# A change to a kernel

A Trainium2 kernel in Tile. Each change is traced through the code before it is run; then its result is given, and at the end why.

## The inputs

From the reference program:

~~~python
D_MODEL = 1024
BATCH = 1
SEQ = 1024
DEPTH = 1
DEC_BATCH = 8
DEC_SEQ = 4
PAST_LEN = 8192
PAGE_SIZE = 128
RET_HEADS = 4
RET_DK = 128
RET_DV = 128
RET_W = RET_HEADS * RET_DV
RET_CHUNK = 64
HG_HEADS = 4
HG_DK = 128
HG_DV = 128
HG_W = HG_HEADS * HG_DV
HG_CHUNK = 32
MIX_W = RET_W + HG_W
IN_W = 2 * RET_HEADS * RET_DK + 2 * RET_W + 2 * HG_HEADS * HG_DK + 2 * HG_W
N_MEM = 256
XA_HEADS = 4
XA_HD = D_MODEL // XA_HEADS
D_FF = -(-8 * D_MODEL // (3 * 256)) * 256
ROPE_BASE = 10000.0
EPS = 1e-6
kernel_name = 'hymba_retention_hgrn2_memxattn_step'
_first_inputs = setup_inputs
_narrow_inputs = setup_inputs
~~~

The reference program's inputs, by name, type and shape:

~~~text
x_prompt: float32 [1, 1024, 1024]
x_sample: float32 [8, 4, 1024]
mem_prompt: float32 [1, 256, 1024]
state_ret: float32 [1, 8, 4, 128, 128]
state_hgrn: float32 [1, 8, 4, 128, 128]
cache_mem_k: float32 [1, 8, 256, 4, 256]
cache_mem_v: float32 [1, 8, 256, 4, 256]
g_mix: float32 [1, 1024]
w_in: float32 [1, 1024, 4096]
ret_gain: float32 [1, 512]
hg_gain: float32 [1, 512]
hg_lb: float32 [2, 512]
w_out: float32 [1, 1024, 1024]
g_xa: float32 [1, 1024]
g_mem: float32 [1, 1024]
w_xq: float32 [1, 1024, 1024]
w_xk: float32 [1, 1024, 1024]
w_xv: float32 [1, 1024, 1024]
w_xo: float32 [1, 1024, 1024]
g_ffn: float32 [1, 1024]
w_gate: float32 [1, 1024, 2816]
w_up: float32 [1, 1024, 2816]
w_down: float32 [1, 2816, 1024]
g_final: float32 [1024]
~~~

## The kernel

This version passes the check below. Parts that the changes do not touch are left out, as marked.

~~~python
from contextlib import ExitStack
import numpy as np
import concourse.bass as bass
import concourse.tile as tile
from concourse import mybir
F32 = mybir.dt.float32
F32R = mybir.dt.float32r
U8 = mybir.dt.uint8
I32 = mybir.dt.int32
AF = mybir.ActivationFunctionType
ALU = mybir.AluOpType
AX = mybir.AxisListType
PSUM = bass.MemoryType.PSUM
DRAM = bass.MemoryType.DRAM
P = 128
D = 1024
KT = D // P
TP = 1024
TS = 32
T = TP + TS
GS = (slice(0, 384), slice(384, 768), slice(768, T))
# ... lines 22 to 29 stand in the diff
NB = 8
NC = TP // P
DFF = 2816
FT = DFF // P
NMEM = 256
EPS = 1e-6
XA = 6
KTB = 8
VB = 4
KLEAD = 2
PAUSES = {1: 2, 8: 2, 9: 2, 14: 0, 15: 0, 16: 0, 17: 0}
LEAD = 3
LEADW = 3
DVE_L = 672
W1 = 4
HLEVELS = (1, 2, 4, 8, 16)
class Item:
    def __init__(self, src, kt, xs, evac, cols=GS, start=None, end=None, l_eng="pool", k0=0):
        self.src, self.kt, self.xs, self.evac, self.cols = src, kt, xs, evac, cols
        self.start, self.end, self.l_eng, self.k0 = start, end, l_eng, k0
        self.ks = range(kt)
        self.pieces = 2
        self.wide = False
# ... lines 53 to 58 stand in the diff
            self.steps[self.nstep]()
            self.nstep += 1
    def stepwise(self, ks, steps, before=None):
        self.ks, self.steps, self.nstep = ks, steps, 0
        if before:
            before.before_last = self
def hymba_step(tc, a, outs):
    ctx = ExitStack()
    with ctx:
        ctx.enter_context(tc.manual_schedule())
        build(tc, ctx, a, outs)
def build(tc, ctx, a, outs):
# ... lines 71 to 73 left out
    def newpool(name, bufs=1, stack=ctx, **kw):
# ... lines 75 to 78 left out
    wp = newpool("wp", bufs=4)
# ... lines 80 to 83 left out
    ps = newpool("ps", space=PSUM)
    def psum(tag, bufs):
        return ps.tile([P, 512], F32, name=tag, tag=tag, bufs=bufs)
# ... lines 87 to 94 left out
    def tmp(nm):
        return gz.tile([P, GW], F32, name=nm, tag=nm)
# ... lines 97 to 103 left out
    def tick():
        for s in list(sides):
            if next(s, "end") == "end":
                sides.remove(s)
    def drain(*gens):
        todo = list(gens) or list(sides)
        while any(s in sides for s in todo):
# ... lines 111 to 114 left out
    wq = []
    wstate = {"raw": 0, "split": 0}
    raws, splits = {}, {}
    KH = KT // 2
    def halves(n):
        return [slice(lo, min(n, lo + KH)) for lo in range(0, n, KH)]
    def wtile(name, n, dt=F32R):
        return wp.tile([P, n, P], dt, name=name, tag=name)
    def wcol(w, k):
        return w[0][k // KH][:, k % KH], w[1][k // KH][:, k % KH]
    def w_load(src):
        t = wtile("wraw", src.shape[0] // P, F32)
# ... lines 127 to 132 stand in the diff
            raws[i] = []
            src = it.src if isinstance(it.src, tuple) else [it.src[ks.start * P:ks.stop * P] for ks in halves(it.kt)]
            for part in src:
                raws[i].append(w_load(part))
            wstate["raw"] += 1
    def split2(h_, l_, src, e):
# ... lines 139 to 144 stand in the diff
            w = it.dst() if it.dst else None
            splits[i] = ([], [])
            for n_, (ks, raw) in enumerate(zip(halves(it.kt), raws.pop(i))):
                h_, l_ = [t[:, ks] for t in w] if w else [wtile(n, ks.stop - ks.start) for n in ("wh", "wl")]
# ... lines 149 to 154 stand in the diff
        i = 0
        for (lh, ll), (rh, rl) in pairs:
            for l_, r_ in ((lh, rh), (lh, rl), (ll, rh)):
                pe.matmul(out, l_, r_, start=(first and i == 0), stop=(last and i == n - 1), **kw)
                i += 1
    def pairs_of(it, w, c, ks):
        xh, xl = it.xs()
        return [(wcol(w, k), (xh[it.k0 + k][:, c], xl[it.k0 + k][:, c])) for k in ks]
    def group(it, w, g, nxt=False):
        c = it.cols[g]
        pt = (ob if it.wide and g % 2 else mm)()[:, :c.stop - c.start]
        step = -(-it.kt // it.pieces)
        for lo in range(0, it.kt, step):
            end = lo + step >= it.kt
            mms(pt, pairs_of(it, w, c, it.ks[lo:lo + step]), first=(lo == 0), last=end)
            if nxt and lo == 0:
                w_split()
            if end:
                if it.before_last and g == len(it.cols) - 1:
# ... lines 174 to 176 left out
    done = [0]
    def k_outer(it, w):
        banks = [f()[:, :c.stop - c.start] for f, c in zip((mm, ob, ob), it.cols[:it.side_by_side])]
        for n_, k in enumerate(it.ks):
            it.prepare(n_ + LEAD + 1)
            for pt, c in zip(banks, it.cols):
                mms(pt, pairs_of(it, w, c, (k,)), first=(n_ == 0), last=(n_ == it.kt - 1))
            if n_ == it.kt // 2:
                w_split()
            tick()
        for g, pt in enumerate(banks):
            it.evac(pt, g)
            tick()
        for g in range(len(banks), len(it.cols)):
            group(it, w, g)
    def run(items):
        for it in items:
            i = done[0]
            assert wq[i] is it
            if it.start:
                it.start()
            w = splits.pop(i)
            if it.steps:
                k_outer(it, w)
            else:
                for g in range(len(it.cols)):
# ... lines 203 to 205 left out
            if it.steps or len(it.cols) < 2:
                w_raw()
            done[0] += 1
# ... lines 209 to 218 left out
    for n, r in (("g_mix", 8), ("hg_lb", 8), ("g_xa", 8), ("g_mem", 8), ("g_ffn", 8), ("ret_gain", 4), ("hg_gain", 4)):
        gcol[n] = (row, r)
        row += r
    def gain(n, k):
        c = gcol[n][0] + k
        return gains[:, c:c + 1]
    rb = {"t": tp.tile([P, T], F32, name="rbc", tag="rbc", bufs=1)}
    def split_cols(dst, src, c, scale=None):
        xh, xl = dst
        if scale is None:
            act.activation(xh[:, c], src[:, c], AF.Copy)
            for e, cc in ((dve, slice(c.start, c.start + DVE_L)), (pool, slice(c.start + DVE_L, c.stop))):
                e.tensor_tensor(xl[:, cc], src[:, cc], xh[:, cc].bitcast(F32), op=ALU.subtract)
        else:
            act.activation(xh[:, c], src[:, c], AF.Copy, scale=scale)
            dve.scalar_tensor_tensor(xl[:, c], src[:, c], scale, xh[:, c].bitcast(F32), op0=ALU.mult, op1=ALU.subtract)
    def rstd_small(out, ss, n, scale=1.0 / D, eps=EPS):
        rows = out.shape[0]
        t = tp.tile([P, 16], F32, name="rs", tag="rs", bufs=3)
        dve.tensor_scalar(t[:rows, :n], ss, scale, eps, op0=ALU.mult, op1=ALU.add)
# ... lines 239 to 241 left out
    def add_square(acc, x, c, first):
        if first:
            act.activation(acc[:, c], x[:, c], AF.Square)
        else:
            sq = tmp("sg")
            w = c.stop - c.start
            act.activation(sq[:, :w], x[:, c], AF.Square)
            pool.tensor_tensor(acc[:, c], acc[:, c], sq[:, :w], op=ALU.add)
    def rstd_bcast(acc, extra):
        st = sm()
        for i in range(9):
            rows = P if i < 8 else TS
            pe.matmul(st[:rows, i:i + 1], acc[:, i * P:i * P + rows], ones[:, 0:1], start=True, stop=True)
        r = tp.tile([P, 16], F32, name="rr", tag="rr", bufs=2)
        rstd_small(r[:, 0:8], st[:, 0:8], 8)
        rstd_small(r[:TS, 8:9], st[:TS, 8:9], 1)
# ... lines 258 to 273 left out
    xT_d = dr.tile([KT, P, T], F32, name="xT_d")
    x1_d = dr.tile([KT, P, T], F32, name="x1_d")
# ... lines 276 to 279 left out
    cols = hw.tile([P, 4, NH], F32, name="cols")
# ... lines 281 to 289 left out
    X = {"h": [xtile("h", k) for k in range(KT)], "l": [xtile("l", k) for k in range(KT)]}
# ... lines 291 to 297 left out
    def to_tokens(src, dst, parts, scale=None, sscale=None):
        kw = {} if scale is None else {"scale": scale}
        for half in parts:
            if half < 2:
                pt = sm()
                for c in range(4):
                    lo = half * 512 + c * P
                    pe.transpose(pt[:, c * P:(c + 1) * P], src[:, lo:lo + P], ident)
                act.activation(dst[:, half * 512:half * 512 + 512], pt, AF.Copy, **kw)
            else:
                pt = sm()
                pe.transpose(pt[:TS, :P], src[:, TP:T], ident)
                act.activation(dst[:TS, TP:TP + P], pt[:TS, :P], AF.Copy, **({} if sscale is None else {"scale": sscale}))
    def mix(j, q, att, atts, vtok, ktok, dec, decs, s0, s_out_p, s_out_s, eps):
# ... lines 312 to 315 left out
        def states(half):
            u = ub()
            for c in range(4):
                cc = half * 4 + c
                pe.matmul(u[:, c * P:(c + 1) * P], ktok[:, cc * P:(cc + 1) * P], vtok[:, cc * P:(cc + 1) * P], start=True, stop=True)
            for c in range(4):
                cc = half * 4 + c
                if cc == 0:
                    dve.tensor_copy(S[:, 0], u[:, :P])
                else:
                    dve.scalar_tensor_tensor(S[:, cc], S[:, cc - 1], dec(cc), u[:, c * P:(c + 1) * P], op0=ALU.mult, op1=ALU.add)
        def outputs(half):
            po = ob()
            for c in range(4):
                cc = half * 4 + c
                dst = po[:, c * P:(c + 1) * P]
                pe.matmul(dst, att[:, cc * P:(cc + 1) * P], vtok[:, cc * P:(cc + 1) * P], start=True, stop=(cc == 0))
                if cc:
                    pe.matmul(dst, q[:, cc * P:(cc + 1) * P], S[:, cc - 1], start=False, stop=True)
            return po.rearrange("p (c e) -> p c e", c=4)
        def norm1(po, n, rows):
            on = hwt("on", [P, 4, P], bufs=2)
            act.activation(on[:rows, :n], po, AF.Square)
            s_ = tp.tile([P, 4], F32, name="oss", tag="oss", bufs=3)
            dve.tensor_reduce(s_[:rows, :n], on[:rows, :n], axis=AX.X, op=ALU.add)
# ... lines 341 to 375 left out
        for half in range(2):
            vx = hwt("vx", [TS, 4, P])
            dve.tensor_tensor(vx, vtok[:TS, TP:TP + P].unsqueeze(1).to_broadcast([TS, 4, P]),
                              bsel[:, half * 4:half * 4 + 4].unsqueeze(2).to_broadcast([TS, 4, P]), op=ALU.mult)
            if half == 0:
# ... lines 381 to 384 left out
            if half == 0:
                back(ns[0], 1, TS, TP)
            for i in range(4):
                b = half * 4 + i
# ... lines 389 to 391 left out
    def hgrn_chain(h, t):
# ... lines 393 to 401 left out
        for half in range(2):
# ... lines 403 to 416 left out
        while n <= 64:
# ... lines 418 to 421 left out
            bc = 64 // n
# ... lines 423 to 485 left out
        for half in range(2):
# ... lines 487 to 518 left out
        return Item(w_in(col), KT, xs, ev, start=start, end=end)
    def hgrn_items(h):
# ... lines 521 to 542 left out
        order = [iq, if_, iv, ig] if h == 0 else [ig, iq, if_, iv]
        order[-1].end = lambda: (drain_heads(), side(hgrn_chain(h, t)))
# ... lines 545 to 569 left out
    for it in mix_items[:3]:
        it.l_eng = "both"
    wq += mix_items
# ... lines 573 to 583 left out
        src = a[n] if n == "hg_lb" else a[n][0:1]
# ... lines 585 to 612 left out
    xraw = [act_tile(k) for k in range(KT)]
# ... lines 614 to 616 left out
    def x_unit(g, k):
# ... lines 618 to 623 left out
        act.activation(X["h"][k][:, c], pt, AF.Copy, scale=gain("g_mix", k))
        if k % 2:
            act.activation(xraw[k][:, c], pt, AF.Copy)
        else:
            dve.tensor_copy(xraw[k][:, c], pt)
        dve.scalar_tensor_tensor(X["l"][k][:, c], pt, gain("g_mix", k), X["h"][k][:, c].bitcast(F32), op0=ALU.mult, op1=ALU.subtract)
    def x_squares(i, rows):
        if i % 2:
            act.activation(junk[0][:rows], xt[i][:rows], AF.Square, accum_out=ss[:rows, i:i + 1])
# ... lines 633 to 641 left out
    def lower_bound():
# ... lines 643 to 645 left out
        dve.tensor_tensor(lw[:, 1], lb0, lw[:, 0], op=ALU.subtract)
        dve.tensor_tensor(lw[:, 2], lb1, lw[:, 0], op=ALU.subtract)
        act.activation(lw[:, 1:3], lw[:, 1:3], AF.Exp)
        act.activation(lw[:, 0, 0:1], ones[:, 0:1], AF.Sigmoid)
        dve.tensor_tensor(lw[:, 3], lw[:, 1], lw[:, 2], op=ALU.add)
        dve.reciprocal(lw[:, 3], lw[:, 3])
        dve.tensor_tensor(lower, lw[:, 1], lw[:, 3], op=ALU.mult)
        dve.tensor_scalar(oml, lower, -1.0, 1.0, op0=ALU.mult, op1=ALU.add)
    put_gains(0)
    lower_bound()
    xunits = [(g, k) for g in GO for k in range(KT)]
# ... lines 657 to 660 left out
    for n in ("g_xa", "g_mem", "g_ffn", "ret_gain", "hg_gain"):
        load_gain(n)
    first = mix_items[:2]
    w_first = []
    for it in first:
        it.start()
    banks = None
    def first_mms(j, g, k):
        mms(banks[j], pairs_of(first[j], w_first[j], GS[g], (k,)), first=(k == 0), last=(k == KT - 1))
    for n_, (g, k) in enumerate(xunits):
        if n_ + AHEAD < len(xunits):
            x_unit(*xunits[n_ + AHEAD])
        if k == 0:
            banks = [mm()[:, :width(g)] for _ in first]
        if n_ == 0:
            w_first.append(splits.pop(0))
        first_mms(0, g, k)
        if n_ < W1:
            if n_ == W1 - 1:
                w_split()
                w_first.append(splits.pop(1))
        elif g != GO[-1]:
            for k_ in range(k + 1) if n_ == W1 else (k,):
# ... lines 684 to 686 left out
        if k == 3 and g != GO[-1]:
            for i, rows in tiles_of(GO[GO.index(g) + 1]):
                x_squares(i, rows)
        if n_ == 1:
            for i, rows in tiles_of(g):
                x_squares(i, rows)
        if n_ == KT - 1:
            put_gains(1)
        if k == KT - 1:
            first[0].evac(banks[0], g)
            if g == GO[-1]:
                w_split()
                for k_ in range(KT):
                    first_mms(1, g, k_)
            first[1].evac(banks[1], g)
        if n_ == KT:
# ... lines 703 to 707 left out
    done[0] = 2
# ... lines 709 to 711 left out
    for t, n in ((ret_m, "c_ret_m"), (ret_ms, "c_ret_ms"), (cols, "c_cols"), (rope[0], "c_cos"), (rope[1], "c_sin")):
# ... lines 713 to 720 left out
    def mem_load():
# ... lines 722 to 724 left out
        for c in range(2):
            for i in range(2):
# ... lines 727 to 734 left out
                act.activation(mtok, mtok, AF.Square, accum_out=mss[:, 2 * c + i:2 * c + i + 1])
                yield
        dve.tensor_tensor(mss[:, 0:2], mss[:, 0:2], mss[:, 2:4], op=ALU.add)
# ... lines 738 to 750 left out
    def mem_split_k(k):
        src = kvs["mT"][k // 4][:, k % 4]
        h_, l_ = kvs["memh"][k // 4][:, k % 4], kvs["meml"][k // 4][:, k % 4]
        act.activation(h_, src, AF.Copy, scale=gain("g_mem", k))
        dve.scalar_tensor_tensor(l_, src, gain("g_mem", k), h_.bitcast(F32), op0=ALU.mult, op1=ALU.subtract)
    def k32(m):
        return kvs["k32"][m // 4][:, m % 4]
    def kv_proj_item(wname, m, is_k, l_eng):
        def ev(pt, g):
            if is_k:
                t32 = k32(m)
            else:
                t32 = tmp("sg")[:, :NMEM]
            dve.tensor_tensor(t32, pt, kvs["rbm"][:, :NMEM], op=ALU.mult)
            def rest():
# ... lines 766 to 769 left out
                st = tmp("z")[:, :NMEM]
                act.activation(st, tt, AF.Copy)
                ms = slice(m * P, (m + 1) * P)
                if not is_k:
                    for i in range(2):
                        act.activation(kvs["vh"][i][:, ms], tt[:, i * P:(i + 1) * P], AF.Copy)
                        dve.tensor_tensor(kvs["vl"][i][:, ms], tt[:, i * P:(i + 1) * P], kvs["vh"][i][:, ms].bitcast(F32), op=ALU.subtract)
                out = mk_o if is_k else mv_o
                yield
                sp.dma_start(out[0, 0].rearrange("(i p) h d -> p i (h d)", p=P)[:, :, ms], st.rearrange("p (i e) -> p i e", i=2))
# ... lines 780 to 783 left out
            if m == 0 and not is_k:
                kvs["vl"] = [btile(4, [P, D], F32R), btile(5, [P, D], F32R)]
        def mem_xs():
            return ([kvs[w_][k // 4][:, k % 4] for k in range(KT)] for w_ in ("memh", "meml"))
        it = Item(a[wname][0, :, m * P:(m + 1) * P], KT, mem_xs, ev, cols=(slice(0, NMEM),), l_eng=l_eng, start=start)
        if is_k and m == 0:
            it.stepwise(range(KT), [lambda k=k: mem_split_k(k) for k in range(KT)])
        return it
    k_items = [kv_proj_item("w_xk", m, True, "both") for m in range(KT)]
    v_items = [kv_proj_item("w_xv", m, False, "both") for m in range(KT)]
    def residual_item(wname, st, m, ks, last, order=ORD, cols=GS):
        def ev(pt, g):
# ... lines 796 to 815 stand in the diff
            q32[m] = act_tile(m)
        def ev(pt, g):
            dve.tensor_tensor(q32[m][:, GS[g]], pt, rb["t"][:, GS[g]], op=ALU.mult)
        return Item(a["w_xq"][0, :, m * P:(m + 1) * P], KT, xs, ev, start=start)
    xq_items = [xq_item(m) for m in range(KT)]
    for it in xq_items:
        it.pieces = 4
    for it in xq_items + ea_items:
        it.l_eng = "both"
    wq += k_items + v_items + c_items + xq_items + ea_items + eb_items
    run(mix_items[2:4])
    for h in range(1, NH):
# ... lines 828 to 834 left out
    def new_operands():
        X.update({w_: [None] * KT for w_ in "hl"})
    def split_k(k, src):
        X["h"][k], X["l"][k] = xtile("h", k), xtile("l", k)
        split_cols((X["h"][k], X["l"][k]), src, slice(0, T))
    def reload(m, src_d, st):
        st["x"][m] = act_tile(m)
        sp.dma_start(st["x"][m], src_d[m])
    def split_o(k):
        split_k(k, heads[k])
    def split_heads():
        for i in range(6):
            yield
        for k in ORD[:6]:
# ... lines 849 to 852 left out
            reload(k, xT_d, st_c)
# ... lines 854 to 862 left out
    def after_c(m):
        sp.dma_start(x1_d[m], st_c["x"][m])
    st_c["acc"] = tp.tile([P, T], F32, name="rbc", tag="rbc", bufs=1)
    st_c["after"] = after_c
    nothing = lambda: None
    c_items[0].stepwise(ORD, [nothing] * 6 + [lambda k=k: split_o(k) for k in ORD[6:]] + [lambda k=k: reload(k, xT_d, st_c) for k in ORD[6:]])
    c_items[-1].ks = ORD
    new_x = {w_: [None] * KT for w_ in "hl"}
    def split_next(k, src, scale):
        new_x["h"][k], new_x["l"][k] = xtile("h", k), xtile("l", k)
        split_cols((new_x["h"][k], new_x["l"][k]), src, slice(0, T), scale)
    xq_items[0].stepwise(ORD, [lambda k=k: split_next(k, st_c["x"][k], gain("g_xa", k)) for k in ORD], c_items[-1])
    run(c_items)
    keyT, kstate = {}, {"made": 0, "used": 0}
    def sample_keys():
# ... lines 878 to 885 left out
        for n in range(NH * NB):
            while kstate["made"] - kstate["used"] >= KTB:
# ... lines 888 to 890 left out
            kb = kbs.pop(n)
# ... lines 892 to 895 left out
            act.activation(keyT[n], pt.rearrange("p (e m) -> p e m", e=2), AF.Copy)
            kstate["made"] += 1
            yield
    def exp_rows(pt, n, rows=P, tag="e", bufs=2):
        nm = tp.tile([P, 2], F32, name="nm", bufs=3)
        dve.tensor_reduce(nm[:rows, :n], pt, axis=AX.X, op=ALU.max, negate=True)
        e = kv.tile([P, n, NMEM], F32, name="e", tag=tag, bufs=bufs)
        s_ = tp.tile([P, 2], F32, name="sme", bufs=3)
        for i in range(n):
            act.activation(e[:rows, i], pt[:, i], AF.Exp, bias=nm[:rows, i:i + 1], accum_out=s_[:rows, i:i + 1])
        return e, s_
    def div_rows(e, s_, n, rows=P):
        r = tp.tile([P, 2], F32, name="smr", bufs=3)
        dve.reciprocal(r[:rows, :n], s_[:rows, :n])
        for i in range(n):
            act.activation(e[:rows, i], e[:rows, i], AF.Copy, scale=r[:rows, i:i + 1])
    def attend(h):
        es, phl = {}, {}
        def stage_a(it):
            pt = sm()
            for tt in range(2):
                ts = slice(it * 256 + tt * P, it * 256 + (tt + 1) * P)
# ... lines 918 to 922 left out
        def stage_b(it):
            e = es.pop(it)[0]
# ... lines 925 to 931 left out
            act.activation(ph, p3, AF.Copy)
            dve.tensor_tensor(pl, p3, ph.bitcast(F32), op=ALU.subtract)
            phl[it] = (ph, pl)
        def stage_c(it):
            ph, pl = phl.pop(it)
            po = ub()
            for e_ in range(2):
                es_ = slice((2 * h + e_) * P, (2 * h + e_ + 1) * P)
                mms(po[:, e_ * 256:(e_ + 1) * 256], [((kvs["vh"][i][:, es_], kvs["vl"][i][:, es_]), (ph[:, i], pl[:, i])) for i in range(2)])
            for e_ in range(2):
                act.activation(q32[2 * h + e_][:, it * 256:(it + 1) * 256], po[:, e_ * 256:(e_ + 1) * 256], AF.Copy)
        for ops in ("a0", "n0a1", "b0", "n1a2", "c0", "b1", "n2a3", "c1", "b2", "n3c2", "b3", "c3"):
            for n_ in range(0, len(ops), 2):
                {"a": stage_a, "n": stage_n, "b": stage_b, "c": stage_c}[ops[n_]](int(ops[n_ + 1]))
# ... lines 946 to 952 left out
    def sample_attend(h):
        while queried[0] <= h or kstate["made"] < (h + 1) * NB:
            yield
        yield
        st = sm()
        for blk in range(2):
            for e_ in range(2):
                for j in range(VB):
                    pe.matmul(st[32 * j:32 * j + 32, blk * NMEM:(blk + 1) * NMEM], q32[2 * h + e_][:, TP:T],
                              keyT[h * NB + VB * blk + j][:, e_], start=(e_ == 0), stop=(e_ == 1))
        nm = tp.tile([P, 2], F32, name="nm", bufs=3)
        dve.tensor_reduce(nm, st.rearrange("p (b m) -> p b m", b=2), axis=AX.X, op=ALU.max, negate=True)
        s_ = tp.tile([P, 2], F32, name="sme", bufs=3)
        es = [tmp("z")[:, :NMEM] for _ in range(2)]
        for blk in range(2):
            act.activation(es[blk], st[:, blk * NMEM:(blk + 1) * NMEM], AF.Exp, bias=nm[:, blk:blk + 1], accum_out=s_[:, blk:blk + 1])
# ... lines 969 to 972 left out
        for blk in range(2):
            act.activation(es[blk], es[blk], AF.Copy, scale=r[:, blk:blk + 1])
# ... lines 975 to 986 left out
        for blk in range(2):
# ... lines 988 to 996 left out
            if blk == 0:
                for _ in range(4):
                    yield
        so32 = kv.tile([P, 2, NMEM], F32, name="so32", tag="pT", bufs=1)
        act.activation(so32, so_.rearrange("p (b d) -> p b d", b=2), AF.Copy)
# ... lines 1002 to 1012 left out
    def attend_all():
        for h in range(NH):
            while ready[0] <= h:
# ... lines 1016 to 1022 left out
    def attended(h):
        while min(finished.values()) <= h:
            tick()
    def rstd_later(st, extra):
        yield
        yield from rstd_bcast(st["acc"], extra)
    X.update(new_x)
    side(rstd_later(st_c, 1.0 / 16.0))
    load_values(0, 0)
    side(sample_keys())
    new_o = {w_: [None] * KT for w_ in "hl"}
    def split_attended(k):
        attended(k // 2)
        new_o["h"][k], new_o["l"][k] = xtile("h", k), xtile("l", k)
        split_cols((new_o["h"][k], new_o["l"][k]), q32[k], slice(0, T))
    ea_items[0].stepwise(range(4), [lambda k=k: split_attended(k) for k in range(4)] + [lambda m=m: reload(m, x1_d, st_e) for m in range(3)], xq_items[-1])
# ... lines 1039 to 1047 left out
    run(ea_items[:1])
    reload(3, x1_d, st_e)
    ready[0] = NH
    def split_later():
        for k in range(4, KT):
            while min(finished.values()) <= k // 2:
                yield
            split_attended(k)
            yield
            reload(k, x1_d, st_e)
    side(split_later())
    run(ea_items[1:])
# ... lines 1060 to 1065 stand in the diff
    p_d = dr.tile([FT, P, T], F32, name="p_d")
    def slot(nm, dt=F32R):
        if nm[0] == "n":
            return ff.tile([P, T], dt, name=nm, tag=nm)
        return btile(int(nm[1]), None, dt) if nm[0] == "b" else xp.tile([P, T], dt, name=f"x{nm}", tag=f"x{nm}")
    XSLOT = ({1: ("n0", "n1"), 6: ("n2", "n3"), 2: ("n4", "n5"), 7: ("b0", "b1"), 5: ("b2", "b3"), 4: ("b4", "b5"), 3: ("h0", "l0")},
             {no: (f"h{i + 1}", f"l{i + 1}") for i, no in enumerate(PRODUCTS)})
    XB = [{}, {}]
    NQ = KT // 2
    def quarters(t):
        return t.rearrange("p (q c) -> p q c", c=HB)
    def operand(b, no):
        XB[b][no] = tuple(quarters(slot(nm)) for nm in XSLOT[b][no])
    def put(b, no, q, x, e):
        h_, l_ = XB[b][no]
        split2(h_[:, q], l_[:, q], x, e)
    def put_gained(b, no, q, k, c):
# ... lines 1083 to 1121 stand in the diff
            yield
        while done[0] < eb0 + len(EB[0]) + 2:
            yield
# ... lines 1125 to 1178 stand in the diff
        for q in range(NQ):
            put_gained(1, 3, q, q + NQ, c2)
        yield
    def x_rstd():
        st = sm()
        for i in range(9):
            rows = P if i < 8 else TS
            pe.matmul(st[:rows, i:i + 1], acc[:, i * P:i * P + rows], ones[:, 0:1], start=True, stop=True)
        r = tp.tile([P, 16], F32, name="rr", tag="rr", bufs=2)
        rstd_small(r[:, 0:8], st[:, 0:8], 8)
        rstd_small(r[:TS, 8:9], st[:TS, 8:9], 1)
        yield
        t = tp.tile([P, T], F32, name="rbc", tag="rbc", bufs=1)
        rb["t"] = t
        for j in range(3):
            lo, hi = j * 512, min(T, j * 512 + 512)
            pt = sm()
            for i in range(lo // P, -(-hi // P)):
                rows = min(P, T - i * P)
                bcast_cols(pt[:, i * P - lo:i * P - lo + rows], r[:rows, i:i + 1], rows)
            if j % 2:
                act.activation(t[:, lo:hi], pt[:, :hi - lo], AF.Copy)
# ... lines 1201 to 1213 stand in the diff
            nxt = entries[n_ + 1].src if n_ + 1 < len(entries) else None
            for n, src in enumerate((a11, s2, a12, s3, s1, a22, s4)):
                wops[i] = [wtile(w_, NQ) for w_ in ("wh", "wl")]
                split2(*wops[i], src, (dve, pool)[n in (3, 4)])
                if n == 0:
                    dve.tensor_tensor(s1, a21, a22, op=ALU.add)
                    dve.tensor_tensor(s2, s1, a11, op=ALU.subtract)
                if n == 1:
                    pool.tensor_tensor(s3, a11, a21, op=ALU.subtract)
                if n == 2:
                    pool.tensor_tensor(s4, a12, s2, op=ALU.subtract)
                if nxt and n in (2, 3, 5):
                    raw += [w_load(k) for k in {2: nxt[:2], 3: nxt[3:], 5: nxt[2:3]}[n]]
                i += 1
                yield
            if nxt:
                raw = raw[:2] + [raw[3], raw[2]]
    sil = {}
    class Unit:
        def __init__(self, wname, f, is_gate):
            self.f, self.is_gate, self.direct = f, is_gate, None
            self.src = [a[wname][0, r * NQ * P:(r + 1) * NQ * P, c * P:(c + 1) * P] for r, c in ((0, f + 1), (0, f), (1, f + 1), (1, f))]
            self.t, self.u, self.v = {}, {}, {}
        def start(self):
            self.banks = {}
            if self.is_gate:
                for b in range(2):
                    sil[b] = ff.tile([P, 4 * HB], F32, name="sil", tag=f"sil{b}")
        def bank(self, b, no):
            if no not in ADDED:
                self.banks[b, no] = {1: mm, 6: ob, 7: sm, 5: ob}[no]()[:, :HB]
            else:
                self.banks[b, no] = self.banks[b, {2: 1, 4: 7, 3: 5}[no]]
            return self.banks[b, no]
        def result(self, b, i, x, y=None):
            dst = quarters(sil[b])[:, i]
            c = BC[b][i % 2]
            if self.is_gate:
                r = rb["t"]
                if y is None:
                    dve.tensor_tensor(dst, x, r[:, c], op=ALU.mult)
                    return
                dve.tensor_tensor(dst, x, y, op=ALU.add)
                if i == 3:
                    return
                both, c2_ = sil[b][:, (i // 2) * 2 * HB:(i // 2 + 1) * 2 * HB], slice(2 * HB * b, 2 * HB * (b + 1))
                if i == 1:
                    dve.tensor_tensor(dst, dst, r[:, c], op=ALU.mult)
                else:
                    dve.tensor_tensor(both, both, r[:, c2_], op=ALU.mult)
                act.activation(both, both, AF.Silu)
                pool.tensor_tensor(both, both, r[:, c2_], op=ALU.mult)
            elif y is None:
                dve.tensor_tensor(dst, x, dst, op=ALU.mult)
                if self.direct:
                    side(self.rest(b, i, None, dst))
            else:
                t = self.v[b][:, HB:]
                dve.tensor_tensor(t, x, y, op=ALU.add)
                if self.direct:
                    side(self.rest(b, i, t, dst))
                else:
                    pool.tensor_tensor(dst, t, dst, op=ALU.mult)
        def rest(self, b, i, t, dst):
            if t is not None:
                dve.tensor_tensor(dst, t, dst, op=ALU.mult)
            h_, l_ = self.direct[i // 2]()
            split2(h_[:, BC[b][i % 2]], l_[:, BC[b][i % 2]], dst, dve)
            yield
        def post(self, no, b):
            pt = self.banks[b, no]
            if no == 1:
                self.t[b], self.u[b] = tmp("z")[:, :HB], tmp("sg")[:, :HB]
                self.v[b] = ff.tile([P, 2 * HB], F32, name="pt", tag=f"pt{b}")
                act.activation(self.t[b], pt, AF.Copy)
            elif no == 6:
                dve.tensor_tensor(self.u[b], pt, self.t[b], op=ALU.add)
            elif no == 2:
                self.result(b, 0, pt)
            elif no == 7:
                dve.tensor_tensor(self.v[b][:, :HB], pt, self.u[b], op=ALU.add)
            elif no == 5:
                self.result(b, 3, pt, self.v[b][:, :HB])
            elif no == 4:
                self.result(b, 2, pt, self.u[b])
                self.store(b, 1)
            else:
                self.result(b, 1, pt, self.u[b])
                self.store(b, 0)
        def store(self, b, i):
            if self.is_gate or self.direct:
                return
            src = sil[b][:, 2 * i * HB:2 * (i + 1) * HB]
            def out():
                yield
                sp.dma_start(p_d[self.f + i][:, 2 * b * HB:2 * (b + 1) * HB], src)
            side(out())
    def run_units(entries, prep, at=None):
        i = 0
        for n_, u in enumerate(entries):
# ... lines 1314 to 1335 stand in the diff
    FPARTS = (tuple(range(4)) + (FT - 2, FT - 1), tuple(range(4, 10)), tuple(range(10, 15)), tuple(range(15, 20)))
    SETS = (("n4", "n5", "h3", "l3", "b0", "b1", "h4", "l4", "n0", "n1", "n2", "n3"),
            ("b2", "b3", "h5", "l5", "b4", "b5", "h6", "l6", "h0", "l0", "h7", "l7"))
    STAGE = ("h1", "l1", "h2", "l2")
    pX = [{"h": {}, "l": {}} for _ in FPARTS]
    nstage = [0]
    def p_operand(n, i):
        if i not in pX[n]["h"]:
            for j, w_ in enumerate("hl"):
                pX[n][w_][i] = slot(SETS[n % 2][2 * i + j])
        return pX[n]["h"][i], pX[n]["l"][i]
    def p_raw(n, i):
# ... lines 1348 to 1351 left out
    def p_split(n, i, raw, e=dve):
        split2(*p_operand(n, i), raw, e)
    def p_first():
        yield
        raw = [p_raw(0, i) for i in range(2)]
        yield
        raw += [p_raw(0, i) for i in range(2, 4)]
        yield
        yield
        for i in range(4):
            p_split(0, i, raw[i], pool if i % 2 else dve)
            if i == 1:
                yield
    def p_load(n):
        k = len(FPARTS[n])
        raw = [p_raw(n, i) for i in range(len(STAGE))]
        for _ in range(8):
            yield
        for i in range(k):
            p_split(n, i, raw[i])
# ... lines 1372 to 1374 left out
            if len(raw) < k:
                raw.append(p_raw(n, len(raw)))
            yield
    ups[-1].direct = [lambda i=i: p_operand(0, 4 + i) for i in range(2)]
    def down_item(n, m):
        fs = FPARTS[n]
        ms = slice(m * P, (m + 1) * P)
        def ev(pt, g):
            dve.tensor_tensor(x2[m][:, GS[g]], pt, x2[m][:, GS[g]], op=ALU.add)
# ... lines 1384 to 1386 left out
        src = tuple(a["w_down"][0, fs[ks.start] * P:(fs[ks.start] + ks.stop - ks.start) * P, ms] for ks in halves(len(fs)))
        return Item(src, len(fs), lambda: (pX[n]["h"], pX[n]["l"]), ev, start=start)
    downs = [[down_item(n, m) for m in range(KT)] for n in range(len(FPARTS))]
    last = downs[-1]
    nf = len(FPARTS[-1])
    def resident(m):
        def dst():
            names = SETS[0][10:12] if m == 2 else SETS[0][2 * (m - 3):2 * (m - 2)]
            return [slot(nm)[:, :nf * P].rearrange("p (k m) -> p k m", k=nf) for nm in names]
        return dst
    for m in range(2, KT):
        last[m].dst = resident(m)
        last[m].l_eng = "dve" if m % 2 else "pool"
    side(x_first())
    prep = unit_prep(entries)
    def first_weights():
        while wstate["raw"] < len(wq):
            yield
        next(prep)
        while wstate["split"] < len(wq):
            yield
        for i in range(LEADW):
            next(prep)
            yield
    side(first_weights())
    run(eb_items)
# ... lines 1413 to 1419 stand in the diff
        for i in range(2):
            w_raw()
        yield
        w_split()
        yield
    def all_prep():
        yield from prep
        wq.extend(it for part in downs for it in part)
        yield from first_downs()
    run_units(entries, all_prep(), {len(entries) - 1: at_last})
    gf = ff.tile([P, D], F32, name="gf", tag="sil0")
# ... lines 1431 to 1434 left out
    def y_tile():
        nm = yslots[yn[0] % len(yslots)]
        yn[0] += 1
        return slot(nm, F32)[:, :D]
    class Out:
# ... lines 1440 to 1442 left out
        def piece(self, n_, lo, hi, bank):
            rows, t0 = self.rows, self.i * P
            src = bank()[:rows, :(hi - lo) * P]
            for m in range(lo, hi):
                pe.transpose(src[:, (m - lo) * P:(m - lo + 1) * P], x2[m][:, t0:t0 + rows], ident)
            ms = slice(lo * P, hi * P)
            junk_ = ff.tile([P, 2 * HB], F32, name="oj", tag=f"pt{n_ % 2}")
            act.activation(junk_[:rows, :(hi - lo) * P], src, AF.Square, accum_out=self.s[:rows, n_:n_ + 1])
            dve.tensor_tensor(self.y[:rows, ms], src, gf[:rows, ms], op=ALU.mult)
            self.n = n_ + 1
        def norm(self):
            rows = self.rows
            dve.tensor_reduce(self.s[:rows, 3:4], self.s[:rows, 0:self.n], axis=AX.X, op=ALU.add)
            self.r = tp.tile([P, 4], F32, name="orr", tag="orr", bufs=3)
            rstd_small(self.r[:rows, 0:1], self.s[:rows, 3:4], 1)
        def store(self):
            rows, t0 = self.rows, self.i * P
            for half in range(2):
                hs = slice(half * 640, half * 384 + 640)
                if half:
                    act.activation(self.y[:rows, hs], self.y[:rows, hs], AF.Copy, scale=self.r[:rows, 0:1])
                else:
                    dve.tensor_scalar(self.y[:rows, hs], self.y[:rows, hs], self.r[:rows, 0:1], None, op0=ALU.mult)
            dst = y_p[0, t0:t0 + rows] if self.i < 8 else y_s.rearrange("b t d -> (b t) d")
            sp.dma_start(dst, self.y[:rows])
    def final(tiles):
        yield
        for i, rows in tiles:
# ... lines 1471 to 1473 left out
            o.piece(1, 4, KT, ob)
# ... lines 1475 to 1478 left out
    FG = ((slice(0, 512), [(i, P) for i in range(4)]), (slice(2 * GW, T), [(6, P), (7, P), (8, TS)]),
          (slice(512, 2 * GW), [(4, P), (5, P)]))
    ws = []
    i0_ = done[0]
    (w_split(), w_raw())
    for n_, (c, tiles) in enumerate(FG):
        outs_ = []
        for m in range(KT):
            if n_ == 0:
                if i0_ + m + 2 < len(wq):
                    (w_split(), w_raw())
                ws.append(splits.pop(i0_ + m))
            pt = mm()[:, :c.stop - c.start]
            mms(pt, [(wcol(ws[m], k), (pX[-1]["h"][k][:, c], pX[-1]["l"][k][:, c])) for k in range(nf)])
            dve.tensor_tensor(x2[m][:, c], pt, x2[m][:, c], op=ALU.add)
            for _ in range(3):
                tick()
            if n_ == len(FG) - 1:
# ... lines 1497 to 1504 left out
        if n_ < len(FG) - 1:
            side(final(tiles))
        else:
            for o, bank in zip(outs_, (sm, ub)):
                o.piece(2, 6, KT, bank)
# ... lines 1510 to 1513 left out
_INS = ['x_prompt', 'x_sample', 'mem_prompt', 'state_ret', 'state_hgrn', 'cache_mem_k', 'cache_mem_v', 'g_mix', 'w_in',
        'ret_gain', 'hg_gain', 'hg_lb', 'w_out', 'g_xa', 'g_mem', 'w_xq', 'w_xk', 'w_xv', 'w_xo', 'g_ffn', 'w_gate',
# ... lines 1516 to 1518 left out
def shape_constants():
    f = np.float32
    c = {"c_ident": np.eye(P, dtype=f)}
    half = P // 2
    inv = (10000.0 ** (-np.arange(half) / half)).astype(f)
# ... lines 1524 to 1536 left out
    cols = np.zeros((P, 4, NH))
    for h in range(NH):
        cols[:, 0, h] = dk * g[h] ** (P - 1.0 - m)
        cols[:TS, 1, h] = dk * g[h] ** (3.0 - s % 4)
        cols[:, 2, h] = EPS * g[h] ** (-2.0 * (m + 1))
        cols[:TS, 3, h] = EPS * g[h] ** (-2.0 * (s % 4 + 1))
    c["c_cols"] = cols.astype(f)
    lm = np.zeros((P, len(HLEVELS), NC, 64), np.uint8)
    for i, n in enumerate(HLEVELS):
# ... lines 1546 to 1552 left out
def kernel(**inputs):
# ... lines 1554 to 1559 left out
    for name, arr in data.items():
        arrays[f"in_{name}_dram"] = arr
        aps[name] = nc.dram_tensor(f"in_{name}_dram", arr.shape, mybir.dt.from_np(arr.dtype), kind="ExternalInput").ap()
    outs = [nc.dram_tensor(f"out_{i}_dram", shape, F32, kind="ExternalOutput").ap() for i, shape in enumerate(_OUTS)]
# ... lines 1564 to 1567 left out
~~~

## The check

Each version is built for the chip and then run in the instruction-level simulator with its race detector on. The run must end, and the outputs must be finite and agree with the reference within bounds. A version can fail by a data race, a semaphore race, a deadlock, NaN or inf, wrong values, a read of memory that it has not written, or a refusal by the build. The simulator fills memory that was never written with NaN and refuses most reads of bytes that still belong to an earlier tile. Tile gives a tile its slot at its first write; tiles of one tag take their slots in the order in which the code first writes them, while other ready work may be reordered; a deadlock over slots is found when the kernel is built.

## Change 1, to the kernel above

~~~diff
--- before.py
+++ after.py
@@ -22,8 +22,9 @@
 GW = 384
 HB = T // 4
 BC = ((slice(0, HB), slice(HB, 2 * HB)), (slice(2 * HB, 3 * HB), slice(3 * HB, T)))
-EB = ((0, 1, 6, 2, 3, 7, 4, 5), (6, 7, 2, 3, 0, 4, 1, 5))
-EBQ = (2, 3, 0, 1)
+EB = ((0, 4, 1, 5, 2, 6, 3, 7), (6, 7, 2, 3, 0, 4, 1, 5))
+EBQ = ((0, 1, 2, 3), (2, 3, 0, 1))
+KEPT = {2: "sum0", 3: "sum1", 1: "sil0"}
 PRODUCTS = (1, 6, 2, 7, 5, 4, 3)
 ADDED = (2, 4, 3)
 NH = 4
@@ -53,6 +54,8 @@
         self.steps = None
         self.side_by_side = 3
         self.dst = None
+        self.same = None
+        self.split = None
         self.before_last = None
     def prepare(self, n):
         while self.nstep < min(n, len(self.steps)):
@@ -127,6 +130,8 @@
         sp.dma_start(t, src.rearrange("(k p) m -> p k m", p=P))
         return t
     def w_raw():
+        while wstate["raw"] < len(wq) and wq[wstate["raw"]].same:
+            wstate["raw"] += 1
         i = wstate["raw"]
         if i < len(wq):
             it = wq[i]
@@ -139,6 +144,9 @@
         act.activation(h_, src, AF.Copy)
         e.tensor_tensor(l_, src, h_.bitcast(F32), op=ALU.subtract)
     def w_split():
+        while wstate["split"] < len(wq) and wq[wstate["split"]].same:
+            splits[wstate["split"]] = wq[wstate["split"]].same.split
+            wstate["split"] += 1
         i = wstate["split"]
         if i < len(wq):
             it = wq[i]
@@ -149,6 +157,7 @@
                 split2(h_, l_, raw, (pool, dve)[n_ % 2] if it.l_eng == "both" else pool if it.l_eng == "pool" else dve)
                 splits[i][0].append(h_)
                 splits[i][1].append(l_)
+            it.split = splits[i]
             wstate["split"] += 1
     def mms(out, pairs, first=True, last=True, **kw):
         n = 3 * len(pairs)
@@ -796,20 +805,24 @@
             c = cols[g]
             x = st["x"][m]
             dve.tensor_tensor(x[:, c], pt, x[:, c], op=ALU.add)
-            if last:
+            if last and "have" in st:
+                st["have"].add((m, c.start))
+                if g == len(cols) - 1:
+                    block_squares(x, slice(cols[0].start, c.stop), m == order[0])
+            elif last:
                 add_square(st["acc"], x, c, m == order[0])
         def end():
             if last and "after" in st:
                 st["after"](m)
         rows = slice(ks.start * P, ks.stop * P)
         return Item(a[wname][0, rows, m * P:(m + 1) * P], len(ks), xs, ev, cols=cols, end=end, k0=ks.start)
-    st_c, st_e = {"x": {}}, {"x": {}}
+    st_c, st_e = {"x": {}}, {"x": {}, "have": set()}
     c_items = [residual_item("w_out", st_c, m, range(KT), True) for m in ORD]
     ea_items = [residual_item("w_xo", st_e, m, range(4), False) for m in range(XA)]
     eb_items = [residual_item("w_xo", st_e, m, range(4 if m < XA else 0, KT), True, order, BC[b])
                 for b, order in enumerate(EB) for m in order]
-    for i, it in enumerate(eb_items):
-        it.l_eng, it.wide = "both" if i < KT else "dve", True
+    for it in eb_items:
+        it.l_eng, it.wide = "both" if it.kt == KT else "dve", True
     q32 = {}
     def xq_item(m):
         def start():
@@ -1060,6 +1073,7 @@
     drain()
     kv_ctx.close()
     ff = newpool("ff", reuse_waits="tile")
+    eb0 = done[0]
     x2 = st_e["x"]
     acc = tp.tile([P, T], F32, name="rbc", tag="rbc", bufs=1)
     st_e["acc"] = acc
@@ -1083,39 +1097,52 @@
         h_, l_ = XB[b][no]
         act.activation(h_[:, q], x2[k][:, c], AF.Copy, scale=gain("g_ffn", k))
         dve.scalar_tensor_tensor(l_[:, q], x2[k][:, c], gain("g_ffn", k), h_[:, q].bitcast(F32), op0=ALU.mult, op1=ALU.subtract)
-    eb0 = done[0]
-    def x_src(b, q):
-        src = ff.tile([P, 4 * HB], F32, name="sil", tag=f"sil{q % 2}")
-        bc = slice(2 * HB * b, 2 * HB * (b + 1))
-        act.activation(src[:, :2 * HB], x2[q][:, bc], AF.Copy, scale=gain("g_ffn", q))
-        dve.tensor_scalar(src[:, 2 * HB:], x2[q + NQ][:, bc], gain("g_ffn", q + NQ), None, op0=ALU.mult)
-        return [quarters(src)[:, i] for i in range(4)]
-    def x_ready(b, q):
-        return done[0] > eb0 + len(EB[0]) * b + max(EB[b].index(q), EB[b].index(q + NQ))
-    def x_t12(q, b11, b12, b22):
+    for m, nm in KEPT.items():
+        one, two = (eb_items[len(EB[0]) * b + EB[b].index(m)] for b in range(2))
+        one.dst, two.same = (lambda nm=nm: list(ff.tile([P, 2, NQ, P], F32R, name="kept", tag=nm).rearrange("p i q m -> i p q m"))), one
+    sq_t = ff.tile([P, 4 * HB], F32, name="sq", tag="sil1")
+    nsq = [0]
+    def block_squares(x, bc, first):
+        if first:
+            act.activation(acc[:, bc], x[:, bc], AF.Square)
+        else:
+            sq = sq_t[:, 2 * HB * (nsq[0] % 2):2 * HB * (nsq[0] % 2 + 1)]
+            nsq[0] += 1
+            act.activation(sq, x[:, bc], AF.Square)
+            pool.tensor_tensor(acc[:, bc], acc[:, bc], sq, op=ALU.add)
+    def have(b, k, i=1):
+        return (k, BC[b][i].start) in st_e["have"]
+    def less(dst, k, c, t):
+        dve.scalar_tensor_tensor(dst, x2[k][:, c], gain("g_ffn", k), t, op0=ALU.mult, op1=ALU.subtract)
+    def x_b11(b, q):
+        b11 = tmp("z")[:, :HB]
+        act.activation(b11, x2[q][:, BC[b][0]], AF.Copy, scale=gain("g_ffn", q))
+        put(b, 1, q, b11, dve)
         t = ff.tile([P, 2 * HB], F32, name="pt", tag=f"pt{q % 2}")
         t1, t2 = t[:, :HB], t[:, HB:]
-        dve.tensor_tensor(t1, b12, b11, op=ALU.subtract)
-        dve.tensor_tensor(t2, b22, t1, op=ALU.subtract)
-        return t1, t2
+        less(t1, q, BC[b][1], b11)
+        return b11, t1, t2
     def x_first():
         for no in PRODUCTS[:-1]:
             operand(0, no)
-        for q in EBQ:
-            while not x_ready(0, q):
-                yield
-            b11, b12, b21, b22 = x_src(0, q)
-            yield
-            t1, t2 = x_t12(q, b11, b12, b22)
-            put(0, 1, q, b11, dve)
+        for q in EBQ[0]:
+            c1, c2 = BC[0]
+            k = q + NQ
+            while not have(0, q):
+                yield
+            b11, t1, t2 = x_b11(0, q)
+            yield
+            while not have(0, k):
+                yield
+            less(t2, k, c2, t1)
             put(0, 6, q, t2, pool)
-            yield
-            put(0, 2, q, b21, dve)
-            t3 = b12
-            pool.tensor_tensor(t3, b22, b12, op=ALU.subtract)
-            t4 = b11
-            dve.tensor_tensor(t4, b21, t2, op=ALU.subtract)
+            put_gained(0, 2, q, k, c1)
+            yield
             put(0, 5, q, t1, dve)
+            t4 = tmp("sg")[:, :HB]
+            less(t4, k, c1, t2)
+            t3 = b11
+            pool.tensor_tensor(t3, t2, b11, op=ALU.subtract)
             yield
             put(0, 7, q, t3, pool)
             put(0, 4, q, t4, dve)
@@ -1125,54 +1152,55 @@
         operand(0, 3)
         for q in range(NQ):
             put_gained(0, 3, q, q + NQ, BC[0][1])
-            yield
+            if q % 2:
+                yield
         yield from x_second()
     def x_second():
         for no in PRODUCTS[:3]:
             operand(1, no)
-        for q in EBQ:
-            while not x_ready(1, q):
-                yield
-            b11, b12, b21, b22 = x_src(1, q)
-            yield
-            t1, t2 = x_t12(q, b11, b12, b22)
-            put(1, 1, q, b11, dve)
-            put(1, 6, q, t2, pool if q != EBQ[-1] else dve)
-            put(1, 2, q, b21, dve)
+        for q in EBQ[1]:
+            c1, c2 = BC[1]
+            k = q + NQ
+            while not have(1, q):
+                yield
+            _, t1, t2 = x_b11(1, q)
+            while not have(1, k, 0):
+                yield
+            put_gained(1, 2, q, k, c1)
+            while not have(1, k):
+                yield
+            less(t2, k, c2, t1)
+            put(1, 6, q, t2, pool if q != EBQ[1][-1] else dve)
             yield
     def x_third():
         c1, c2 = BC[1]
         def scratch(nm):
             return quarters(slot(nm, F32))
-        def gained(dst, half, c, e):
+        def gained(dst, c):
             for q in range(NQ):
-                k = q + NQ * half
-                if e is act:
-                    act.activation(dst[:, q], x2[k][:, c], AF.Copy, scale=gain("g_ffn", k))
-                else:
-                    dve.tensor_scalar(dst[:, q], x2[k][:, c], gain("g_ffn", k), None, op0=ALU.mult)
+                act.activation(dst[:, q], x2[q][:, c], AF.Copy, scale=gain("g_ffn", q))
+        def all_less(dst, c, t):
+            for q in range(NQ):
+                less(dst[:, q], q + NQ, c, t[:, q])
         def out(no, x):
             operand(1, no)
             h_, l_ = XB[1][no]
             for qs in (slice(0, 2), slice(2, NQ)):
                 split2(h_[:, qs], l_[:, qs], x[:, qs], dve)
-        b12, b22, t3 = (scratch(nm) for nm in ("h6", "l7", "h7"))
-        gained(b12, 0, c2, act)
-        gained(b22, 1, c2, dve)
-        dve.tensor_tensor(t3, b22, b12, op=ALU.subtract)
+        b12, t3 = scratch("h6"), scratch("h7")
+        gained(b12, c2)
+        all_less(t3, c2, b12)
         out(7, t3)
         yield
         b11 = scratch("h7")
-        gained(b11, 0, c1, act)
+        gained(b11, c1)
         t1, t2 = b12, b11
-        dve.tensor_tensor(t1, b12, b11, op=ALU.subtract)
-        dve.tensor_tensor(t2, b22, t1, op=ALU.subtract)
+        pool.tensor_tensor(t1, b12, b11, op=ALU.subtract)
+        all_less(t2, c2, t1)
         out(5, t1)
         yield
         t4 = t2
-        for q in range(NQ):
-            k = q + NQ
-            dve.scalar_tensor_tensor(t4[:, q], x2[k][:, c1], gain("g_ffn", k), t2[:, q], op0=ALU.mult, op1=ALU.subtract)
+        all_less(t4, c1, t2)
         out(4, t4)
         yield
         operand(1, 3)
@@ -1201,13 +1229,13 @@
             else:
                 dve.tensor_copy(t[:, lo:hi], pt[:, :hi - lo])
         yield
-    sums = [ff.tile([P, 2, NQ, P], F32, name=f"sum{i}", tag=f"sum{i}") for i in range(2)]
-    s1, s2, s3, s4 = (sums[i // 2][:, i % 2] for i in range(4))
     wops = {}
     def unit_prep(entries):
         raw = [w_load(src) for src in entries[0].src]
         i = 0
         yield
+        sums = [ff.tile([P, 2, NQ, P], F32, name=f"sum{i}", tag=f"sum{i}") for i in range(2)]
+        s1, s2, s3, s4 = (sums[i // 2][:, i % 2] for i in range(4))
         for n_ in range(len(entries)):
             a21, a11, a22, a12 = raw
             raw = []
@@ -1314,22 +1342,24 @@
             u.start()
             if at and n_ in at:
                 at[n_]()
-            for n, no in enumerate(PRODUCTS):
-                if no not in XB[1]:
-                    next(x3)
-                w = wops.pop(i)
+            for nos in ((1, 6), (2, 7), (5, 4), (3,)) if n_ == 0 else [(no,) for no in PRODUCTS]:
+                ws = [wops.pop(i + j) for j in range(len(nos))]
                 for b in range(2):
-                    mms(u.bank(b, no), [((w[0][:, q], w[1][:, q]), (XB[b][no][0][:, q], XB[b][no][1][:, q])) for q in range(NQ)],
-                        first=no not in ADDED, skip_group_check=True)
-                next(prep, None)
+                    for no, w in zip(nos, ws):
+                        mms(u.bank(b, no), [((w[0][:, q], w[1][:, q]), (XB[b][no][0][:, q], XB[b][no][1][:, q])) for q in range(NQ)],
+                            first=no not in ADDED, skip_group_check=True)
+                i += len(nos)
+                if n_ == 0 and nos[0] in (1, 2):
+                    next(rstd)
+                for _ in nos:
+                    next(prep, None)
+                for b in range(2):
+                    for no in nos:
+                        u.post(no, b)
                 if n_ == 0:
-                    if n < 2:
-                        next(rstd)
-                    next(x3, None)
-                for b in range(2):
-                    u.post(no, b)
+                    for _ in {1: 1, 2: 2, 5: 1, 3: 0}[nos[0]] * (0,):
+                        next(x3)
                 tick()
-                i += 1
     gates = [Unit("w_gate", f, True) for f in range(0, FT, 2)]
     ups = [Unit("w_up", f, False) for f in range(0, FT, 2)]
     entries = [u for pair in zip(gates, ups) for u in pair]
@@ -1413,7 +1443,6 @@
     drain()
     rstd = x_rstd()
     x3 = x_third()
-    next(x3)
     def at_last():
         side(p_first())
     def first_downs():
~~~

### Trace

1. Hunks in order.
   - `EB[0]` is reordered, `EBQ` gets two rows, and `KEPT` maps m=2,3,1 to tags sum0, sum1, sil0.
   - `Item` gains `same` and `split`; `w_raw`/`w_split` skip `same` items and alias their splits.
   - `ev` records `have` and calls `block_squares`; `l_eng` changes for some eb items.
   - The kept tiles, `sq_t` (tag sil1), `less` and `x_b11` are new; `x_first`, `x_second` and `x_third` are rewritten.
   - `sums` moves inside `unit_prep`.
   - `run_units` groups the products of unit 0 as (1,6), (2,7), (5,4), (3,), with `next(rstd)` and `next(x3)` moved.
   - The early `next(x3)` is dropped.

2. Do the kept indices match? For m=2, `one` is eb[4] and `two` is eb[10]. For m=3 they are eb[6] and eb[11]; for m=1, eb[2] and eb[14]. All have m < 6, so kt=4 and k0=4 in both blocks. `halves(4)` gives one slice, and `wcol` reads `h_[:, k]` for k in 0..3. `it.split = splits[i]` for eb[4] is set before index 10 is aliased. Operands agree.

3. Can `raws.pop(i)` miss? Both counters skip 10, 11 and 14, and each non-skipped item is loaded and split in the old order. No key is missing.

4. Are weight slots enough once the splits run further ahead? The lead before was one item. Item 9 now splits 12, item 10 splits 13, and item 11 skips 14 and splits 15, so `wstate["split"]` reaches `len(wq)` three items earlier. `first_weights` then emits p0, p1, p2 around items 11 and 12. Tag wh has 4 slots: 12, 13, 15 and p0 fill them, p1 needs 12's slot, and p2 needs 13's. ACT, and DVE behind it, stall until PE ends item 13. PE can run 12 and 13 on two mm and two ob banks (`k_outer` takes `ob` twice at once), provided item 11 was already evacuated. The exact tick positions are in left-out lines. With one tick after each evacuation, no cycle forms.

5. Are the kept bytes overwritten early? sum0 is last read by eb[10], and `s1` is first written no sooner than the ticks of item 11. sum1 is last read by eb[11], and `s3` is written one tick after `s1`. sil0 is last read by eb[14], before the first gate result. `sq_t` on sil1 ends with eb[15]. A kept tile takes 2·4·128·4 = 4096 bytes, against 4224 for sil, so those tags grow nothing.

6. Does the algebra hold? t1 = b12−b11 and t2 = b22−t1. Then t3 = t2−b11 = b22−b12 and t4 = b21−t2, each the same as before. `block_squares` squares columns `cols[0].start` to `c.stop`, 528 wide, once per m and block; its first m is 0 in block 0 and 6 in block 1, which initialises both halves of `acc`. Values agree up to rounding.

7. Are the slots of x_second free? `operand(1, ...)` uses h1..h3 and l1..l3, which items 8 and 9 (m=6,7, kt=8) still read. The first write waits on `have(1, 2)`, set by item 10. `x_third` holds b12 in h6 and t3, then b11, in h7. `out(4, t4)` reuses h6 after `out(5, t1)` has read it, and product 3 takes h7 after t4 is read. These close by program order and tracked tiles.

8. Are the operands of unit 0 ready? Group (1,6) uses products made in x_second. One `next(x3)` makes 7, two more make 5 and 4, and one more makes 3, each before the group using it. The weights: p0,p1 are popped, then two `next(prep)` make p3,p4; (2,7) pops p2,p3; the next two make p5,p6. Counts hold.

9. Are PSUM banks free where `next(rstd)` now runs? Before, both calls came at n=0 and n=1, after products 1 and 6 only, which use `mm` and `ob`. No `sm` bank of the unit was live then. Now the second call comes after the matmuls of (2,7).

10. The second step of `x_rstd` takes three more: `pt = sm()` for j=0,1,2, each written by PE through `bcast_cols` and read by `dve.tensor_copy(t[:, lo:hi], ...)` for j=0 and 2. With two sm slots, the pt of j=0 must wait for a product-7 tile to be released. That release needs `dve.tensor_tensor(self.v[b][:, :HB], pt, self.u[b], ...)`, which stands after the j=0 copy on DVE. The DVE queue is strict FIFO, by the Trainium skill's PSUM page, and `tc.manual_schedule()` suggests the written order is kept. The cycle: PE waits for the slot, the slot for post 7 on DVE, and post 7 for the copy that needs PE.

11. How many sm banks are there? The defining lines are left out. The Trainium skill's PSUM page gives 8 banks per partition, and `psum` makes a [P,512] fp32 tile, one bank. The two blocks of a unit need at least two each of mm, ob and sm, and `ub` needs one, so at most one bank is spare. A third sm exists only if ub has one bank and mm and ob two each. With three, j=0, 1 and 2 would reuse the third slot in turn and the cycle vanishes.

12. Other operands: Pool never touches PSUM in the new lines, since `pool.tensor_tensor(t3, t2, b11, ...)`, the sum into `acc` and t1 in x_third all read SBUF. `less` has SBUF inputs with a [P,1] gain.

13. Ranking: the sm cycle in unit 0 would be certain on every schedule if sm has two banks; the further-ahead weight splits are a smaller risk of the same kind. Values, coverage and slot reuse otherwise close. The forecast is a deadlock over PSUM slots, with real doubt because the sm count is not printed.

Verdict before the run: it deadlocks (chance of passing: 40 in 100).

### Result

The version deadlocked.

~~~text
DeadlockException: Deadlock detected!
Tile wh_10103 (needed by I-10105, InstActivation from kernel.py::144) is waiting for a slot of tag 'wh' (without tag= or offset=, a tile's tag is its name) of pool 'wp' (bufs=4); all of that tag's slots are held by wh_10003, wh_10072, wh_10078, wh_10091.
Tile wraw_10349 (needed by I-10350, InstDMACopy from kernel.py::130) is waiting for a slot of tag 'wraw' (without tag= or offset=, a tile's tag is its name) of pool 'wp' (bufs=4); all of that tag's slots are held by wraw_10017, wraw_10019, wraw_10108, wraw_10110.
Tile o_10184 (needed by I-10185, InstMatmult from kernel.py::167) is waiting for a slot of tag 'o' (without tag= or offset=, a tile's tag is its name) of pool 'ps' (bufs=2); all of that tag's slots are held by o_10096, o_10146.
If the tiles on a line above must be live at the same time, raise bufs= for their tag or give some of them another tag.
  line 1593, in kernel: with tile.TileContext(nc) as tc:
~~~

## Trying a fix

Step 4 counts the slots. The ids fit p2 as wh_10103: its split2 needs a fifth wh slot beside item 13 (wh_10003), item 15 (wh_10072), p0 and p1 (wh_10078, wh_10091). Six matmuls separate o_10096 from wh_10103, so a tick likely falls inside item 11's second group. DVE then meets p2's subtract before that bank's evacuation. PE finishes item 12 in o_10146 but item 13 needs o_10184, while p2 waits for item 13's weights. wraw_10349 is queued behind this. The `same` skip in w_split set it off by reaching len(wq) three items early. The three preps must start no earlier than item 13. The second next(rstd), between product 7's sm matmuls and their posts, risks the same kind of cycle (step 10), so it moves before them.

~~~diff
--- before.py
+++ after.py
@@ -1350,5 +1350,6 @@
                             first=no not in ADDED, skip_group_check=True)
                 i += len(nos)
-                if n_ == 0 and nos[0] in (1, 2):
+                if n_ == 0 and nos[0] == 1:
+                    next(rstd)
                     next(rstd)
                 for _ in nos:
@@ -1434,5 +1435,5 @@
             yield
         next(prep)
-        while wstate["split"] < len(wq):
+        while wstate["split"] < len(wq) or done[0] < eb0 + len(EB[0]) + 5:
             yield
         for i in range(LEADW):
~~~

From item 13 on, wh holds items 13 and 15, p0 and p1; p2 waits only for item 13, whose open ob bank lets PE finish it, as with the last items before the change. Both rstd steps now run with no product 7 bank live, and rb["t"] is still set before post 2. By the drain after eb_items the three preps are complete. What remains is a hidden slot or race fault in the rewritten x parts, whose pool sizes are partly left out. Chance of passing: 77 in 100.

The patched version passed the check.

The run confirms that holding the preps until item 12 is done removes the reported deadlock; it was not run on a chip. The gate gives up the earlier preps. "must start no earlier than item 13" is too strong: p0 had a slot in item 11. Moving the second `next(rstd)` guesses at the left-out `sm` count, adds order not shown to be needed, and no run tested it alone. The tick position was also a guess.

## Why change 1 failed

The rule is that a split may wait for a slot only if PE can finish the slot's holder without an evacuation queued behind that split; it follows from `bufs=4` and the written order of ACT and DVE. Before the change each `w_split` call served one item. The last split came in item 14, and the third prep split then waited for item 14 itself, whose `ob` bank was already taken, so PE could finish it.

On a chip. The build stops while the instructions are being ordered, so no program exists and nothing reaches a chip.

The trace in hindsight. The verdict was right, but by a wrong cause: steps 10 and 13 blame `sm`, a tag absent from the message.
Step 4 had the right chain and dropped it. Its "around items 11 and 12" is off: the ids put all three prep splits in item 11. Its "provided item 11 was already evacuated" fails. "With one tick after each evacuation" does not fit the ids, so "no cycle forms" is false. The tick lines are left out, and the step guessed them.
Step 10's "The cycle" rests on a guess of two `sm` slots; step 11 named the way out, a third slot. The patched version moves that call, so its pass neither shows nor refutes the cycle.
Step 13's "smaller risk of the same kind" was the fault.
Step 4's slot count holds: 12, 13, 15 and p0 make four.

To carry over. When a change makes weight splits run further ahead, by skipping aliased items or otherwise, count the slots held by items still to run plus the released prep splits, and check whether the split that must wait is queued ahead of the evacuation that the holder's matmuls need.
